# Split last output tile of each projection: PSUM bank assignment for the second token half, across the PE projections, the attention output projection and the DVE residual

A Trainium2 kernel in raw Bass, reviewed for correctness before it was run.

## The reference

~~~python
import math
import jax, jax.numpy as jnp
from jax import lax
import numpy as np
D_MODEL = 1024
BATCH = 1
SEQ = 512
DEPTH = 1
HEAD_DIM = 64
ATTN_SCALE = HEAD_DIM ** -0.5
SWA_Q_HEADS = 8
SWA_KV_HEADS = 2
SWA_GROUP = SWA_Q_HEADS // SWA_KV_HEADS
SWA_WINDOW = 128
SWA_BLOCK = 128
MOBA_HEADS = 8
MOBA_BLOCK = 256
MOBA_TOPK = 3
MOBA_Q_CHUNK = 32
NUM_BUCKETS = 32
MAX_EXACT = NUM_BUCKETS // 2
MAX_DISTANCE = 2048
N_ATTN_HEADS = SWA_Q_HEADS + MOBA_HEADS
SWA_Q_W = SWA_Q_HEADS * HEAD_DIM
SWA_KV_W = SWA_KV_HEADS * HEAD_DIM
MOBA_W = MOBA_HEADS * HEAD_DIM
N_BRANCHES = 2
IN_WIDTHS = (SWA_Q_W, SWA_KV_W, SWA_KV_W, MOBA_W, MOBA_W, MOBA_W, D_MODEL, D_MODEL)
IN_TOTAL = SWA_Q_W + 2 * SWA_KV_W + 3 * MOBA_W + N_BRANCHES * D_MODEL
D_FF = 4 * D_MODEL
N_MOD = 6
RMS_EPS = 1e-6
def rmsnorm(x, g):
    xf = x.astype(jnp.float32)
    y = xf * lax.rsqrt(jnp.mean(xf * xf, axis=-1, keepdims=True) + RMS_EPS)
    return (y * g.astype(jnp.float32)).astype(x.dtype)
def modulate(h, shift, scale):
    return h * (1.0 + scale[:, None, :]) + shift[:, None, :]
def t5_bucket(dist):
    n = jnp.maximum(dist, 0)
    nf = jnp.maximum(n, 1).astype(jnp.float32)
    large = MAX_EXACT + (jnp.log(nf / MAX_EXACT) / math.log(MAX_DISTANCE / MAX_EXACT)
                         * (NUM_BUCKETS - MAX_EXACT)).astype(jnp.int32)
    large = jnp.minimum(large, NUM_BUCKETS - 1)
    return jnp.where(n < MAX_EXACT, n, large)
def swa_attention(q, k, v, sinks, rel_bias):
    B, S = q.shape[0], q.shape[1]
    L = SWA_BLOCK
    nb = S // L
    qb = q.reshape(B, nb, L, SWA_KV_HEADS, SWA_GROUP, HEAD_DIM)
    kb = k.reshape(B, nb, L, SWA_KV_HEADS, HEAD_DIM)
    vb = v.reshape(B, nb, L, SWA_KV_HEADS, HEAD_DIM)
    pad = ((0, 0), (1, 0), (0, 0), (0, 0), (0, 0))
    kk = jnp.concatenate([jnp.pad(kb, pad)[:, :-1], kb], axis=2)
    vv = jnp.concatenate([jnp.pad(vb, pad)[:, :-1], vb], axis=2)
    s = jnp.einsum('bnqhgd,bnkhd->bnhgqk', qb, kk).astype(jnp.float32) * ATTN_SCALE
    i = jnp.arange(L)[:, None] + L
    j = jnp.arange(2 * L)[None, :]
    dist = i - j
    bias = rel_bias[t5_bucket(dist)][..., :SWA_Q_HEADS].astype(jnp.float32)
    bias = bias.transpose(2, 0, 1).reshape(SWA_KV_HEADS, SWA_GROUP, L, 2 * L)
    kabs = jnp.arange(nb)[:, None, None] * L - L + j[None]
    mask = ((dist >= 0) & (dist < SWA_WINDOW))[None] & (kabs >= 0)
    s = jnp.where(mask[None, :, None, None], s + bias, -jnp.inf)
    sink = sinks.astype(jnp.float32).reshape(SWA_KV_HEADS, SWA_GROUP)[None, None, :, :, None, None]
    m = jnp.maximum(jnp.max(s, axis=-1, keepdims=True), sink)
    p = jnp.exp(s - m)
    p = p / (jnp.sum(p, axis=-1, keepdims=True) + jnp.exp(sink - m))
    o = jnp.einsum('bnhgqk,bnkhd->bnqhgd', p.astype(v.dtype), vv)
    return o.reshape(B, S, SWA_Q_HEADS * HEAD_DIM)
def moba_attention(q, k, v, rel_bias):
    B, S = q.shape[0], q.shape[1]
    H = MOBA_HEADS
    MB = MOBA_BLOCK
    nblk = (S + MB - 1) // MB
    Sp = nblk * MB
    k_eff = max(1, min(MOBA_TOPK, nblk - 1))
    padw = ((0, 0), (0, Sp - S), (0, 0), (0, 0))
    q = jnp.pad(q, padw)
    k = jnp.pad(k, padw)
    v = jnp.pad(v, padw)
    qh = q.transpose(0, 2, 1, 3)
    kb = k.reshape(B, nblk, MB, H, HEAD_DIM).transpose(0, 3, 1, 2, 4)
    vb = v.reshape(B, nblk, MB, H, HEAD_DIM).transpose(0, 3, 1, 2, 4)
    kmean = jnp.mean(kb.astype(jnp.float32), axis=3)
    gate = jnp.einsum('bhsd,bhnd->bhsn', qh.astype(jnp.float32), kmean)
    qblk = jnp.arange(Sp) // MB
    past = jnp.arange(nblk)[None, :] < qblk[:, None]
    gate = jnp.where(past, gate, -jnp.inf)
    _, idx = lax.top_k(gate, k_eff)
    valid = jnp.arange(k_eff)[None, :] < qblk[:, None]
    table_b = rel_bias[:, SWA_Q_HEADS:].T.astype(jnp.float32)
    bi = jnp.arange(B)[:, None, None, None]
    hi = jnp.arange(H)[None, :, None, None]
    hi5 = hi[..., None]
    n_chunks = Sp // MOBA_Q_CHUNK
    def chunk_fn(ci):
        start = ci * MOBA_Q_CHUNK
        q_c = lax.dynamic_slice_in_dim(qh, start, MOBA_Q_CHUNK, axis=2)
        idx_c = lax.dynamic_slice_in_dim(idx, start, MOBA_Q_CHUNK, axis=2)
        valid_c = lax.dynamic_slice_in_dim(valid, start, MOBA_Q_CHUNK, axis=0)
        qpos = start + jnp.arange(MOBA_Q_CHUNK)
        own = start // MB
        k_sel = kb[bi, hi, idx_c]
        v_sel = vb[bi, hi, idx_c]
        s_past = jnp.einsum('bhqd,bhqrkd->bhqrk', q_c, k_sel).astype(jnp.float32) * ATTN_SCALE
        kpos_past = idx_c[..., None] * MB + jnp.arange(MB)
        bias_past = table_b[hi5, t5_bucket(qpos[:, None, None] - kpos_past)]
        s_past = jnp.where(valid_c[None, None, :, :, None], s_past + bias_past, -jnp.inf)
        s_past = s_past.reshape(B, H, MOBA_Q_CHUNK, k_eff * MB)
        k_own = lax.dynamic_index_in_dim(kb, own, axis=2, keepdims=False)
        v_own = lax.dynamic_index_in_dim(vb, own, axis=2, keepdims=False)
        s_own = jnp.einsum('bhqd,bhkd->bhqk', q_c, k_own).astype(jnp.float32) * ATTN_SCALE
        dist_own = qpos[:, None] - (own * MB + jnp.arange(MB))[None, :]
        bias_own = table_b[:, t5_bucket(dist_own)]
        s_own = jnp.where(dist_own >= 0, s_own + bias_own, -jnp.inf)
        p = jax.nn.softmax(jnp.concatenate([s_past, s_own], axis=-1), axis=-1)
        p_past = p[..., :k_eff * MB].reshape(B, H, MOBA_Q_CHUNK, k_eff, MB)
        p_own = p[..., k_eff * MB:]
        o = (jnp.einsum('bhqrk,bhqrkd->bhqd', p_past.astype(v_sel.dtype), v_sel)
             + jnp.einsum('bhqk,bhkd->bhqd', p_own.astype(v_own.dtype), v_own))
        return o
    out = lax.map(chunk_fn, jnp.arange(n_chunks))
    out = out.transpose(1, 0, 3, 2, 4).reshape(B, Sp, H * HEAD_DIM)
    return out[:, :S]
def first_inputs(seed: int = 0) -> dict:
    key = jax.random.key(seed)
    ks = jax.random.split(key, 16)
    f32 = jnp.float32
    nrm = lambda k, shape, s: jax.random.normal(k, shape, f32) * s
    return {
        "x": nrm(ks[0], (BATCH, SEQ, D_MODEL), 1.0),
        "c": nrm(ks[1], (BATCH, D_MODEL), 1.0),
        "ada_w": nrm(ks[2], (DEPTH, D_MODEL, N_MOD * D_MODEL), D_MODEL ** -0.5),
        "ada_b": nrm(ks[3], (DEPTH, N_MOD * D_MODEL), 0.02),
        "norm1_g": 1.0 + nrm(ks[4], (DEPTH, D_MODEL), 0.02),
        "norm2_g": 1.0 + nrm(ks[5], (DEPTH, D_MODEL), 0.02),
        "w_in": nrm(ks[6], (DEPTH, D_MODEL, IN_TOTAL), D_MODEL ** -0.5),
        "attn_sinks": nrm(ks[7], (DEPTH, SWA_Q_HEADS), 0.5),
        "rel_bias": nrm(ks[8], (NUM_BUCKETS, N_ATTN_HEADS), 0.5),
        "w_branch_a": nrm(ks[9], (DEPTH, SWA_Q_W, D_MODEL), SWA_Q_W ** -0.5),
        "w_branch_b": nrm(ks[10], (DEPTH, MOBA_W, D_MODEL), MOBA_W ** -0.5),
        "w_out": nrm(ks[11], (DEPTH, D_MODEL, D_MODEL), D_MODEL ** -0.5),
        "w_mlp_in": nrm(ks[12], (DEPTH, D_MODEL, D_FF), D_MODEL ** -0.5),
        "w_mlp_out": nrm(ks[13], (DEPTH, D_FF, D_MODEL), D_FF ** -0.5),
        "final_g": 1.0 + nrm(ks[14], (D_MODEL,), 0.02),
    }
def first_block(x, c, ada_w, ada_b, norm1_g, norm2_g, w_in, attn_sinks, rel_bias,
              w_branch_a, w_branch_b, w_out, w_mlp_in, w_mlp_out, final_g):
    B, S = x.shape[0], x.shape[1]
    offsets = []
    acc = 0
    for w in IN_WIDTHS[:-1]:
        acc += w
        offsets.append(acc)
    cs = jax.nn.silu(c)
    for l in range(DEPTH):
        mod = cs @ ada_w[l] + ada_b[l]
        shift1, scale1, gate1, shift2, scale2, gate2 = jnp.split(mod, N_MOD, axis=-1)
        h = modulate(rmsnorm(x, norm1_g[l]), shift1, scale1)
        proj = h @ w_in[l]
        qa, ka, va, qb, kb, vb, ga, gb = jnp.split(proj, offsets, axis=-1)
        ya = swa_attention(qa.reshape(B, S, SWA_Q_HEADS, HEAD_DIM),
                           ka.reshape(B, S, SWA_KV_HEADS, HEAD_DIM),
                           va.reshape(B, S, SWA_KV_HEADS, HEAD_DIM),
                           attn_sinks[l], rel_bias) @ w_branch_a[l]
        yb = moba_attention(qb.reshape(B, S, MOBA_HEADS, HEAD_DIM),
                            kb.reshape(B, S, MOBA_HEADS, HEAD_DIM),
                            vb.reshape(B, S, MOBA_HEADS, HEAD_DIM),
                            rel_bias) @ w_branch_b[l]
        merged = jax.nn.sigmoid(ga) * ya + jax.nn.sigmoid(gb) * yb
        x = x + gate1[:, None, :] * (merged @ w_out[l])
        h2 = modulate(rmsnorm(x, norm2_g[l]), shift2, scale2)
        y = jnp.square(jax.nn.relu(h2 @ w_mlp_in[l])) @ w_mlp_out[l]
        x = x + gate2[:, None, :] * y
    return rmsnorm(x, final_g)
DEPTH_2 = 2
CHUNK = 64
N_A = DEPTH_2 // 2
N_B = DEPTH_2 - N_A
CONV_WIDTH = 3
N_HEADS = 16
HEAD_DIM_2 = D_MODEL // N_HEADS
D_FF_2 = -(-8 * D_MODEL // (3 * 256)) * 256
Q_BLOCK = 128
LN_EPS = 1e-5
DEEPNORM_ALPHA = (2.0 * DEPTH_2) ** 0.25
DEEPNORM_BETA = (8.0 * DEPTH_2) ** -0.25
def layer_norm(x, g, b):
    xf = x.astype(jnp.float32)
    mu = jnp.mean(xf, axis=-1, keepdims=True)
    var = jnp.mean(jnp.square(xf - mu), axis=-1, keepdims=True)
    y = (xf - mu) * lax.rsqrt(var + LN_EPS) * g + b
    return y.astype(x.dtype)
def modulate_2(x, shift, scale):
    return x * (1.0 + scale[:, None, :]) + shift[:, None, :]
def short_conv_mixer(h, w_in, conv_w, w_out):
    d = h.shape[-1]
    gb, gc, v = jnp.split(h @ w_in, 3, axis=-1)
    u = gc * v
    conv = lax.conv_general_dilated(
        u, conv_w[:, None, :].astype(u.dtype),
        window_strides=(1,), padding=[(CONV_WIDTH - 1, 0)],
        dimension_numbers=("NWC", "WIO", "NWC"), feature_group_count=d)
    return (gb * conv) @ w_out
def shared_kv(x, c, w_ada_kv, b_ada_kv, w_k, w_v, w_f, b_f):
    bsz, s, _ = x.shape
    kv_shift, kv_scale = jnp.split(jax.nn.silu(c) @ w_ada_kv + b_ada_kv, 2, axis=-1)
    h = modulate_2(x, kv_shift, kv_scale)
    k = (h @ w_k).reshape(bsz, s, N_HEADS, HEAD_DIM_2).transpose(0, 2, 1, 3)
    v = (h @ w_v).reshape(bsz, s, N_HEADS, HEAD_DIM_2).transpose(0, 2, 1, 3)
    log_f = jax.nn.log_sigmoid((h @ w_f + b_f).astype(jnp.float32))
    log_fcum = jnp.cumsum(log_f, axis=1).transpose(0, 2, 1)
    return k, v, log_fcum
def forgetting_attention(h, w_q, k, v, log_fcum, w_o):
    bsz, s, d = h.shape
    q = (h @ w_q).reshape(bsz, s, N_HEADS, HEAD_DIM_2).transpose(0, 2, 1, 3) * (HEAD_DIM_2 ** -0.5)
    outs = []
    for i in range(s // Q_BLOCK):
        q0 = i * Q_BLOCK
        kend = q0 + Q_BLOCK
        qb = q[:, :, q0:kend]
        kb = k[:, :, :kend]
        vb = v[:, :, :kend]
        logits = jnp.einsum("bhqd,bhkd->bhqk", qb, kb, preferred_element_type=jnp.float32)
        logits = logits + log_fcum[:, :, q0:kend, None] - log_fcum[:, :, None, :kend]
        qpos = q0 + jnp.arange(Q_BLOCK)
        kpos = jnp.arange(kend)
        logits = jnp.where(kpos[None, :] <= qpos[:, None], logits, -jnp.inf)
        p = jax.nn.softmax(logits, axis=-1)
        outs.append(jnp.einsum("bhqk,bhkd->bhqd", p.astype(vb.dtype), vb))
    o = jnp.concatenate(outs, axis=2).transpose(0, 2, 1, 3).reshape(bsz, s, d)
    return o @ w_o
def swiglu(h, w_gate, w_up, w_down):
    return (jax.nn.silu(h @ w_gate) * (h @ w_up)) @ w_down
def second_inputs(seed: int = 0) -> dict:
    key = jax.random.key(seed)
    ks = jax.random.split(key, 24)
    D, F, H = D_MODEL, D_FF_2, N_HEADS
    nrm = lambda k, shape, scale: jax.random.normal(k, shape, jnp.float32) * scale
    return {
        "x": nrm(ks[0], (BATCH, SEQ, D), 1.0),
        "c": nrm(ks[1], (BATCH, D), 1.0),
        "w_ada": nrm(ks[2], (DEPTH_2, D, N_MOD * D), 0.5 * D ** -0.5),
        "b_ada": nrm(ks[3], (DEPTH_2, N_MOD * D), 0.02),
        "conv_w_in": nrm(ks[4], (N_A, D, 3 * D), D ** -0.5),
        "conv_w": nrm(ks[5], (N_A, CONV_WIDTH, D), CONV_WIDTH ** -0.5),
        "conv_w_out": nrm(ks[6], (N_A, D, D), DEEPNORM_BETA * D ** -0.5),
        "w_ada_kv": nrm(ks[7], (D, 2 * D), 0.5 * D ** -0.5),
        "b_ada_kv": nrm(ks[8], (2 * D,), 0.02),
        "w_k": nrm(ks[9], (D, D), D ** -0.5),
        "w_v": nrm(ks[10], (D, D), DEEPNORM_BETA * D ** -0.5),
        "w_f": nrm(ks[11], (D, H), D ** -0.5),
        "b_f": jax.random.uniform(ks[12], (H,), jnp.float32, 1.0, 5.0),
        "attn_w_q": nrm(ks[13], (N_B, D, D), D ** -0.5),
        "attn_w_o": nrm(ks[14], (N_B, D, D), DEEPNORM_BETA * D ** -0.5),
        "ffn_w_gate": nrm(ks[15], (DEPTH_2, D, F), D ** -0.5),
        "ffn_w_up": nrm(ks[16], (DEPTH_2, D, F), D ** -0.5),
        "ffn_w_down": nrm(ks[17], (DEPTH_2, F, D), DEEPNORM_BETA * F ** -0.5),
        "ln1_g": 1.0 + nrm(ks[18], (DEPTH_2, D), 0.02),
        "ln1_b": nrm(ks[19], (DEPTH_2, D), 0.02),
        "ln2_g": 1.0 + nrm(ks[20], (DEPTH_2, D), 0.02),
        "ln2_b": nrm(ks[21], (DEPTH_2, D), 0.02),
    }
def second_block(x, c, w_ada, b_ada, conv_w_in, conv_w, conv_w_out, w_ada_kv, b_ada_kv,
              w_k, w_v, w_f, b_f, attn_w_q, attn_w_o, ffn_w_gate, ffn_w_up, ffn_w_down,
              ln1_g, ln1_b, ln2_g, ln2_b):
    c_act = jax.nn.silu(c)
    k = v = log_fcum = None
    for l in range(DEPTH_2):
        sh1, sc1, g1, sh2, sc2, g2 = jnp.split(c_act @ w_ada[l] + b_ada[l], N_MOD, axis=-1)
        h = modulate_2(x, sh1, sc1)
        if l < N_A:
            y = short_conv_mixer(h, conv_w_in[l], conv_w[l], conv_w_out[l])
        else:
            if l == N_A:
                k, v, log_fcum = shared_kv(x, c, w_ada_kv, b_ada_kv, w_k, w_v, w_f, b_f)
            j = l - N_A
            y = forgetting_attention(h, attn_w_q[j], k, v, log_fcum, attn_w_o[j])
        x = layer_norm(DEEPNORM_ALPHA * x + g1[:, None, :] * y, ln1_g[l], ln1_b[l])
        h = modulate_2(x, sh2, sc2)
        y = swiglu(h, ffn_w_gate[l], ffn_w_up[l], ffn_w_down[l])
        x = layer_norm(DEEPNORM_ALPHA * x + g2[:, None, :] * y, ln2_g[l], ln2_b[l])
    return x
def setup_inputs(seed=0):
    out = dict(first_inputs(seed))
    for name, value in second_inputs(seed + 1).items():
        if name != "x":
            out[name + "_2"] = value
    return out
def reference(
    x, c, ada_w, ada_b, norm1_g, norm2_g, w_in, attn_sinks, rel_bias, w_branch_a, w_branch_b,
    w_out, w_mlp_in, w_mlp_out, final_g, c_2, w_ada_2, b_ada_2, conv_w_in_2, conv_w_2,
    conv_w_out_2, w_ada_kv_2, b_ada_kv_2, w_k_2, w_v_2, w_f_2, b_f_2, attn_w_q_2, attn_w_o_2,
    ffn_w_gate_2, ffn_w_up_2, ffn_w_down_2, ln1_g_2, ln1_b_2, ln2_g_2, ln2_b_2,
):
    x = first_block(
        x, c, ada_w, ada_b, norm1_g, norm2_g, w_in, attn_sinks, rel_bias, w_branch_a,
        w_branch_b, w_out, w_mlp_in, w_mlp_out, final_g,
    )
    return second_block(
        x, c_2, w_ada_2, b_ada_2, conv_w_in_2, conv_w_2, conv_w_out_2, w_ada_kv_2, b_ada_kv_2,
        w_k_2, w_v_2, w_f_2, b_f_2, attn_w_q_2, attn_w_o_2, ffn_w_gate_2, ffn_w_up_2,
        ffn_w_down_2, ln1_g_2, ln1_b_2, ln2_g_2, ln2_b_2,
    )
_drawn_inputs = setup_inputs
def setup_inputs(seed=0):
    import zlib
    import numpy as np
    out = dict(_drawn_inputs(seed))
    spreads = {}
    factors = {'norm1_g': 8.0,
     'norm2_g': 3.367,
     'attn_sinks': 64.0,
     'final_g': 2.922,
     'b_ada_2': 4.093,
     'w_ada_kv_2': 2.913,
     'b_ada_kv_2': 8.0,
     'w_k_2': 5.517,
     'w_f_2': 8.0,
     'b_f_2': 8.0,
     'attn_w_q_2': 5.52}
    for name, (base, spread) in spreads.items():
        noise = np.random.default_rng([zlib.crc32(name.encode()), seed]).standard_normal(out[name].shape)
        drawn = base * np.exp(spread * noise) if base else spread * noise
        out[name] = __import__('jax').numpy.asarray(drawn.astype(out[name].dtype))
    for name, factor in factors.items():
        out[name] = (out[name] * factor).astype(out[name].dtype)
    return out
~~~

## The kernel before

This version failed with a data race:

~~~text
PsumBankConflict: PSUM bank conflict (core 0): DVE READ(ps) and the earlier PE WRITE(ps) both use PSUM bank 7, partitions 0-31, and nothing orders them: the earlier instruction is PE instruction #1782 and engine DVE is only synchronized with PE instructions through #1770. Two engines may not access one 2048-byte PSUM bank within the same 32-partition quadrant at the same time, reads included and whether or not their bytes overlap (here partitions 0-127 on PE and 0-127 on DVE): the bank is one single-ported RAM per partition and the hardware does not arbitrate. On trn2 the NEFF runs to completion and NRT reports TRAINIUM_NC_ERROR_TYPE_PSUM_COLLISION (NRT_EXEC_COMPLETED_WITH_ERR, code 1004), a colliding read can return corrupted data and a colliding Activation or DVE write is mostly dropped; measured for every pairing of a PE write, an Activation read or write and a DVE read or write in one block, clean across quadrants and across banks. Order the two with a semaphore wait, or put them on different banks. (neuron-cc's scheduler fences such pairs, in a pass concourse does not run; Tile serializes the accesses to each PSUM bank.)
Prior Instruction I-2623 :  PE Matmult out=[dt.float32@ps_set+3840:[[4096, 128], [1, 256]]] in=[dt.float32r@t41_set+3840:[[8192, 128], [1, 256]], dt.float32r@t4_set+1920:[[4096, 128], [1, 128]]] start_tensor_calc=False stop_tensor_calc=True tile_size=(128, 128) tile_position=(0, 0)  update:S[matmul_group_done]++1
[cut]
~~~

Parts that the change does not touch are left out, as marked.

~~~python
import math
from contextlib import ExitStack
import numpy as np
import concourse.bass as bass
from concourse import mybir
F = mybir.dt.float32
R = mybir.dt.float32r
ALU = mybir.AluOpType
ACT = mybir.ActivationFunctionType
P = 128
T = 512
D = 1024
KT = D // P
NEG = -1.0e30
LOW = -3.0e38
RMS_EPS = 1e-6
LN_EPS = 1e-5
ALPHA = math.sqrt(2.0)
QSCALE = 0.125
NW = 2
NRAW = 2
FF1 = 4096
FF2 = 2816
VECS = [("ada_b", 48), ("norm1_g", 8), ("norm2_g", 8), ("final_g", 8), ("b_ada_2", 96), ("b_ada_kv_2", 16),
        ("ln1_g_2", 16), ("ln1_b_2", 16), ("ln2_g_2", 16), ("ln2_b_2", 16), ("conv_w_2", 24)]
VCOL = {}
# ... lines 27 to 30 left out
NV = _n
C_ID, C_ONE, C_MASK, C_HEAD, C_LOW = 0, 128, 256, 768, 784
NC = 786
SKEW = P * 648
ROW = 1024
# ... lines 36 to 54 left out
QA_BANKS = [(6, 7), (0, 4)]
# ... lines 56 to 80 left out
SHAPE = {"A": (4, 512), "B": (8, 256), "C": (2, 1024), "S": (8, 256)}
SLOTS = []
# ... lines 83 to 86 left out
ROLE = {}
# ... lines 88 to 112 left out
AT_BRANCH = len(SLOTS)
# ... lines 114 to 121 left out
AT_MLP = len(SLOTS)
# ... lines 123 to 126 left out
AT_CONV = len(SLOTS)
# ... lines 128 to 132 left out
AT_FFN = len(SLOTS)
plan_ffn2(0)
AT_Q = len(SLOTS)
for _h in range(2):
    plan_a("attn_w_q_2", 0, 512 * _h, 2)
AT_FOX = len(SLOTS)
# ... lines 139 to 141 left out
AT_O = len(SLOTS)
for _g in range(4):
    plan_b("attn_w_o_2", 256 * _g)
AT_LAST = len(SLOTS)
# ... lines 146 to 148 left out
AT_ROLE = {role: n for n, role in ROLE.items()}
BEFORE, UP_BEFORE = {}, {}
# ... lines 151 to 155 left out
PIECED = {0, 1} | set(range(4, 12)) | set(range(AT_FOX + 3, AT_O + 2)) | {
    s + 1 for s in (AT_MLP, AT_CONV, AT_FFN, AT_Q, AT_LAST)}
SEQ = {"causal": ["v0", "t2", "v1", "t3", "+t0", "v2", "+t1", "v3"],
       "swa": ["v0", "v1", "+t0", "v2", "v3", "+t1"]}
LEAD = {"causal": [8, 8, 8, 9, 10, 11, 12, 12], "swa": [10, 11, 12, 12, 12, 13]}
NORM = {"causal": 1, "swa": 0}
OFF = {"causal": [0, 128, 384, 768], "swa": [0, 128, 384, 640]}
TGROUPS = {"causal": [[0], [1], [2], [3]], "swa": [[0, 1], [2, 3]]}
TBASE = {"causal": [0, 512, 896, 1152], "swa": [0, 256, 512, 768]}
TNEED = {"causal": [0, 1, 2, 3], "swa": [0, 0, 1, 1]}
TBLOCKS = {"causal": {j: list(range(j, 4)) for j in range(4)}, "swa": {0: [0, 1], 1: [1, 2], 2: [2, 3], 3: [3]}}
# ... lines 167 to 245 left out
ACT_MOVES = {1: {"score": 2.5, "t": -1.5, "norm": 1.5, "out": 2.5, "evac": -3.5, "piece": -3.5},
             2: {"score": 2.5, "t": -1.5, "out": 1.5, "evac": 5.5, "piece": 5.5}}
DVE_MOVES = {1: {"score": -2.5, "out": 3.5, "norm": -1.5},
# ... lines 249 to 253 left out
ADA = []
# ... lines 255 to 257 left out
ADA_STREAM = len(ADA)
# ... lines 259 to 262 left out
ADA_OF = {j[2]: n for n, j in enumerate(ADA)}
def ada_columns(col0, n):
    return [ADA_OF[c] for c in range(col0, col0 + n, 2)]
ADA_PARTS = [("branch", AT_BRANCH, AT_MLP - 4, AT_MLP, 1.25, 2), ("mlp", AT_MLP, AT_MLP + 28, AT_CONV, 1.6, 3),
             ("conv", AT_CONV, AT_CONV + 11, AT_FFN - 2, 1.2, 3)]
ADA_SUMS, ADA_LOADS, ADA_REST, ADA_BUF = {}, {}, {}, {}
# ... lines 269 to 288 left out
FIRST_ADA = [_j + 4 * _w for _j in range(4) for _w in range(2)]
for _j in FIRST_ADA:
    ADA_BUF[_j] = ("start", _j)
def build(nc, a, out_t, scratch):
    with ExitStack() as ctx:
        names = [0]
        def sb(stack, shape, dt):
            names[0] += 1
            return stack.enter_context(nc.sbuf_tensor(f"t{names[0]}", [P] + shape, dt))
        banks = ctx.enter_context(nc.psum_tensor("ps", [P, 8 * T], F))
# ... lines 299 to 301 left out
        WH = sb(ctx, [NW, 2048], R)
        WL = sb(ctx, [NW, 2048], R)
# ... lines 304 to 322 left out
        with ExitStack() as outer:
# ... lines 324 to 329 left out
            with ExitStack() as ph:
                MG = sb(ph, [2, KT, T], R)
# ... lines 332 to 341 left out
        with ExitStack() as ph:
            ada_mem["conv"] = [sb(ph, [2048], F)[:, :] for _ in range(3)]
            norm_mem["n4"] = norm_memory(ph)
            YC = sb(ph, [2, KT, T], R)
# ... lines 346 to 366 left out
        with ExitStack() as ph:
            Q2 = sb(ph, [16, T], R)
            with ExitStack() as inner:
                KVt = sb(inner, [12288], R)
                pt2 = sb(inner, [2, 1280], R)
                QF = [sb(inner, [T], R) for _ in range(2)]
# ... lines 373 to 384 left out
            short7 = sb(ph, [2, 2, T], R)
            g7_b, u7_b, s7_b = (sb(ph, [1024], F)[:, :] for _ in range(3))
            p7_b, u347_b = (sb(ph, [w], F)[:, :] for w in (256, 512))
            m.append(sb(ph, [T], F)[:, :])
            norm_mem["n7"] = dict(acc=m[0], rs=m[1], sq=m[2:4], dsum=m[4], s=m[5])
        def ada_buffer(j):
            part, i = ADA_BUF[j]
            return ada_mem[part][i]
        def halves(t):
            return t[:, 0, :, :], t[:, 1, :, :]
        ident = cst[:, C_ID:C_ID + P]
        ones = cst[:, C_ONE:C_ONE + P]
        hmask = cst[:, 2 * P:2 * P + 16]
        upper, lower = cst[0:32, 2 * P + 16:2 * P + 17], cst[0:32, 2 * P + 17:2 * P + 18]
        rmse, lne = cols[:, 1:2], cols[:, 2:3]
        cA, cB, cC, cD, cE, cF = (cols[:, 8 + 8 * i:16 + 8 * i] for i in range(6))
        col4 = cols[:, 56:64]
        X = [x_t[:, k, :] for k in range(KT)]
        HH = halves(H_t)
        hq = halves(KVt[:, 0:8192].rearrange("p (s k n) -> p s k n", s=2, k=KT))
        xf = x_t[:, :, :].rearrange("p k n -> p (k n)")
        cs_first = banks[:, T:3 * T]
        blocks = [slice(i * P, (i + 1) * P) for i in range(4)]
        token_halves = [slice(0, 256), slice(256, T)]
        skew, table = scratch["skew"], scratch["table"]
        x_keep = scratch["x"][:, :].rearrange("(kt p) n -> p kt n", p=P)
        sp_b = [xf[:, 0:1280], xf[:, 1280:2560]]
        bias_b = [xf[:, 2560:3072], xf[:, 3072:3584]]
        vt_b = X[7]
        AF = xf[:, 2560:3072]
        z1, z2, z3 = (xf[0:32, 512 * i:512 * (i + 1)] for i in range(3))
        fr = xf[0:32, 3072:3584]
        e1 = xf[0:32, 3584:4096]
        maskT = xf[:, 3584:4096]
        fF = xf[0:32, 1536:2048]
        fhi = KVt[:, 8704:9216]
        KV2 = [KVt[:, 6144 * i:6144 * (i + 1)] for i in range(2)]
        def k_view(b):
            return b[:, 0:4096].rearrange("p (s h n) -> p s h n", s=2, h=4)
        def v_view(b):
            return b[:, 4096:6144].rearrange("p (s t n) -> p s t n", s=2, t=4)
        def forget_cols(t):
            return t.rearrange("p (k a n) -> p k a n", k=KT, a=2)
        gate_cols = wfr[:, :].rearrange("p (k a n) -> p k a n", k=KT, a=1).broadcast_to([P, KT, 2, 16])
        h_all = {0: h4_all, 1: h6_all}
        hidden_t, turned_t, turned_f, sums_t = {0: AC5, 1: AC7}, {0: TT5, 1: TT7}, {0: T5_f, 1: T7_f}, {0: SS5, 1: SS7}
        gate_b, up_b, spare_b = {0: g5_b, 1: g7_b}, {0: u5_b, 1: u7_b}, {0: s5_b, 1: s7_b}
        first_b, part_b = {0: p5_b, 1: p7_b}, {0: u345_b, 1: u347_b}
        def hidden_of(l, f):
# ... lines 434 to 517 left out
        def signals(text):
            return [Signal(ctx.enter_context(nc.semaphore(n))) for n in text.split()]
# ... lines 520 to 552 left out
        def stage_end(on, s, *engines):
            for e in () if on.counting else engines:
                on.wait_ge(ends[e, s], "end", s)
        ends = {}
        def at_end(e, s, signal):
            ends[e, s] = signal
            signal.also("end", s)
        def program_pe(pe, on):
            slot, freed = [0], {}
            def take(kind, w, r0, c0):
                n = slot[0]
                assert SLOTS[n] == (kind, w, r0, c0), (n, SLOTS[n], kind, w, r0, c0)
                slot[0] += 1
                return n
            def claim(b):
                for signal, event in freed.pop(b, ()):
                    on.wait_ge(signal, *event)
            def mm3(o, wh, wl, xh, xl, first, last):
                pe.matmul(o, wh, xh, start=first, stop=False)
                pe.matmul(o, wh, xl, start=False, stop=False)
                return pe.matmul(o, wl, xh, start=False, stop=last)
            def of_h(site):
                return lambda k: (HH[0][:, k, :], HH[1][:, k, :], [(lows_of(site), (site, k))])
            def highs_first(s, n, src, bset, name):
                hi, lo = slot_view(WH, n), slot_view(WL, n)
                for kt in range(4):
                    xh, xl, ready = src(kt)
                    on.wait_ge(a_hi, name, kt)
                    for i in range(4):
                        if kt == 0:
                            claim(4 * bset + i)
                        pe.matmul(psum[4 * bset + i][:, :], hi[:, kt, blocks[i]], xh, start=kt == 0, stop=False)
                    for i in range(4):
                        pe.matmul(psum[4 * bset + i][:, :], lo[:, kt, blocks[i]], xh, start=False, stop=False)
                    for signal, event in ready:
                        on.wait_ge(signal, *event)
                    for i in range(4):
                        ins = pe.matmul(psum[4 * bset + i][:, :], hi[:, kt, blocks[i]], xl, start=False, stop=False)
                ins.then_inc(mm.sem, mm.up("slot", n))
            def of_tile(t, name, *more):
                return lambda k: (t[:, 0, k, :], t[:, 1, k, :], [(d_lo, (name, *more, k))])
            def gemm_a(w, r0, c0, nslots, src, bset, key, frees, last="i", mid=None, first=None, normed=None, halved=False):
                for s in range(nslots):
                    n = take("A", w, r0 + 512 * s, c0)
                    slot_lo(on, n)
                    if normed and not s:
                        highs_first(s, n, src, bset, normed)
                        continue
                    hi, lo = slot_view(WH, n), slot_view(WL, n)
                    final = s == nslots - 1
                    def tile(i, kt, begin, end, t=slice(0, T)):
                        xh, xl, ready = src(kt)
                        for signal, event in ready:
                            on.wait_ge(signal, *event)
                        if kt == 0:
                            claim(4 * bset + i)
                        c = blocks[i]
                        return mm3(psum[4 * bset + i][:, t], hi[:, kt % 4, c], lo[:, kt % 4, c], xh[:, t], xl[:, t], begin, end)
                    ks = range(4 * s, 4 * s + 4)
                    if final and last == "i":
                        for i in range(4):
                            if i == 3 and halved:
                                for h, t in enumerate(token_halves):
                                    for kt in ks:
                                        ins = tile(i, kt, kt == 0, kt == ks[3] and (nslots == 1 or h == 1), t)
                                    ins.then_inc(mm.sem, mm.up(*key, i, h))
                                mm.also(*key, i)
                            else:
                                for kt in ks:
                                    ins = tile(i, kt, kt == 0, kt == ks[3])
                                ins.then_inc(mm.sem, mm.up(*key, i))
                            if i == 3:
                                mm.also("slot", n)
                            freed[4 * bset + i] = frees(i)
                            if i == 1 and mid:
                                mid()
                    else:
                        for kt in ks:
                            for i in range(4):
                                ins = tile(i, kt, kt == 0, final and kt == ks[3])
                                if final and kt == ks[3]:
                                    ins.then_inc(mm.sem, mm.up(*key, i))
                                    freed[4 * bset + i] = frees(i)
                            if kt == 2 and first:
                                first()
                        if not final:
                            ins.then_inc(mm.sem, mm.up("slot", n))
                        else:
                            mm.also("slot", n)
            def norm_shift(site, spare, signal, *event):
                claim(spare)
                on.wait_ge(signal, *event)
                pe.matmul(psum[spare][:, :], ones, X[0], start=True, stop=True).then_inc(mm.sem, mm.up(site, "shift"))
                freed[spare] = [(a_norm, (site, "shift"))]
            def idle_products(n):
                claim(6)
                for _ in range(n):
                    pe.matmul(psum[6][:, 0:256], ident, cst[:, 0:256], start=True, stop=True)
            def norm_finish(site, layer, acc, rs_last):
                m = norm_mem[site]
                q, d, r = psum[3], psum[7], psum[5]
                idle = site != "n1"
                claim(3)
                if layer:
                    if idle:
                        idle_products(3)
                    claim(1)
                    for i, c in enumerate(blocks):
                        on.wait_ge(acc, "dsum", site, i // 2)
                        ins = pe.matmul(psum[1][:, i:i + 1], m["dsum"][:, c], ones[:, 0:1], start=True, stop=True)
                    ins.then_inc(mm.sem, mm.up(site, "means"))
                    freed[1] = [(a_norm, (site, "squared"))]
                    for i, c in enumerate(blocks):
                        on.wait_ge(acc, "acc", site, 7, i // 2)
                        ins = pe.matmul(q[:, i:i + 1], m["acc"][:, c], ones[:, 0:1], start=True, stop=True)
                    ins.then_inc(mm.sem, mm.up(site, "sums"))
                    claim(7)
                    pe.matmul(d[:, :], ones, m["dsum"], start=True, stop=True).then_inc(mm.sem, mm.up(site, "mean"))
                    freed[7] = [(d_norm, (site, "centred", 7))]
                else:
                    on.wait_ge(acc, "acc", site, 6 if idle else 7)
                    for i, c in enumerate(blocks):
                        ins = pe.matmul(q[:, i:i + 1], m["acc"][:, c], ones[:, 0:1], start=i == 0, stop=not idle,
                                        skip_group_check=True)
                    if idle:
                        idle_products(1)
                        for i, c in enumerate(blocks):
                            on.wait_ge(a_norm, site, "sq", 7, i // 2)
                            ins = pe.matmul(q[:, i:i + 1], m["sq"][0][:, c], ones[:, 0:1], start=False, stop=True,
                                            skip_group_check=True)
                    ins.then_inc(mm.sem, mm.up(site, "sums"))
                    if idle:
                        idle_products(1)
                freed[3] = [(a_norm, (site, "root"))]
                claim(5)
                on.wait_ge(d_norm, site, "recip")
                for i, c in enumerate(blocks):
                    ins = pe.matmul(r[:, c], col4[:, i:i + 1].broadcast_to([P, P]), ident, start=True, stop=True)
                ins.then_inc(mm.sem, mm.up(site, "rs"))
                freed[5] = [(d_norm, (site, rs_last, 7))]
                if idle and site != "n7":
                    idle_products(4)
            def score(st, h, i, bank):
                hd = heads[st][h]
                k0, _, N = score_span(hd, i)
                tok, kr = blocks[i], slice(k0, k0 + N)
                claim(bank)
                on.wait_ge(d_lo, *hd["qt"])
                on.wait_ge(d_lo, *hd["kt"])
# ... lines 702 to 713 left out
                pe.matmul(o, q[:, tok], hd["k"][1][:, kr], start=False, stop=True).then_inc(mm.sem, mm.up("score", st, h, i))
                freed[bank] = [(d_soft, ("top", st, h, i))]
            def transposes(st, h, g, bank):
                hd = heads[st][h]
                claim(bank)
                for n, (i, col) in enumerate(group_blocks(hd["kind"], g)):
                    if i == 3:
                        on.wait_ge(a_exp, "scaled", st, h, 3)
# ... lines 722 to 724 left out
                ins.then_inc(mm.sem, mm.up("turned", st, h, g))
                freed[bank] = [(d_lo, ("pt", st, h, g))]
            def weighted(st, h, j):
                hd = heads[st][h]
                kind, bank = hd["kind"], 4 + h % 2
                n, b0 = len(TBLOCKS[kind][j]) * P, TBASE[kind][j]
                if j == 0:
                    claim(bank)
                    for event in hd["vt"]:
                        on.wait_ge(d_lo, *event)
# ... lines 735 to 741 left out
                if j == 3:
                    freed[bank] = [(d_lo, ("out", st, h))]
            def job_frees(name, i):
                if name in ("qa0", "qa1", "qb0", "qb1"):
# ... lines 746 to 748 left out
                if name[0] == "g":
                    return [(a_evac, ("gate", 2 * int(name[1]) + i))]
                if name[-2] == "k":
                    return [(d_lo, (name, 2 * i + 1))]
                return [(d_lo, (name, i))]
            def job_unit(name, n, i, u, bank, site):
# ... lines 755 to 759 left out
                if u == 0:
                    claim(bank)
                if name[-2:-1] == "v" and name != "kva":
                    half, tok = u // 4, blocks[2 * i + u // 4]
                    o = psum[bank][:, 256 * half:256 * half + 256]
                    for kt in (2 * (u % 4), 2 * (u % 4) + 1):
                        on.wait_ge(lows_of(site), site, kt)
                        ins = mm3(o, HH[0][:, kt, tok], HH[1][:, kt, tok], hi[:, kt, :], lo[:, kt, :], kt == 0, kt == 7)
                else:
                    on.wait_ge(lows_of(site), site, u)
                    ins = mm3(psum[bank][:, :], hi[:, u, blocks[i]], lo[:, u, blocks[i]], HH[0][:, u, :], HH[1][:, u, :],
                              u == 0, u == 7)
                if u == 7:
                    ins.then_inc(mm.sem, mm.up("job", n, i))
                    freed[bank] = job_frees(name, i)
                    if i == 1:
                        mm.also("slot", n)
            def o_unit(n, k, kt, bank, t=slice(0, T)):
                if kt == 0:
                    slot_lo(on, n)
                    claim(bank)
                for h in (2 * kt, 2 * kt + 1):
                    on.wait_ge(d_lo, "out", 2, h)
                c = blocks[k % 2]
                return mm3(psum[bank][:, t], slot_view(WH, n)[:, kt, c], slot_view(WL, n)[:, kt, c], Q2[:, 2 * kt, t],
                           Q2[:, 2 * kt + 1, t], kt == 0, kt == 7)
            def o_tile(n, k, kts, bank):
                if k == 7:
                    for h, t in enumerate(token_halves):
                        for kt in kts:
                            ins = o_unit(n, k, kt, bank, t)
                        ins.then_inc(mm.sem, mm.up("op", k, h))
                    mm.also("op", k)
                    mm.also("slot", n)
                    freed[bank] = [(x_res, ("op", k))]
                    return
                for kt in kts:
                    ins = o_unit(n, k, kt, bank)
                if kts[-1] == 7:
                    ins.then_inc(mm.sem, mm.up("op", k))
                    if k % 2:
                        mm.also("slot", n)
                    freed[bank] = [(x_res, ("op", k))]
            def attention(st, site, tiles_done, turns_done):
                tile, turn, scored = [tiles_done], [turns_done], [0]
                for step in stage_steps[st]:
                    what = step[0]
                    if what == "take":
                        n = step[1]
                        assert slot[0] == n
                        slot[0] += 1
                    elif what == "unit":
                        (name, n), i, u = step[1:]
                        if name == "o":
                            o_unit(n, i, u, 6 + i)
                            continue
                        job_unit(name, n, i, u, 6 + tile[0] % 2, site)
                        tile[0] += u == 7
                    elif what == "score":
                        score(st, step[1], step[2], scored[0] % 2)
# ... lines 820 to 827 left out
            on.wait_ge(d_cols, "neg")
            for i, bank in enumerate((0, 4)):
                pe.matmul(psum[bank][0:16, :], tb33[0:33, :], hot[0:33, T * i:T * (i + 1)], start=True, stop=True).then_inc(
                    mm.sem, mm.up("row", i))
                freed[bank] = [(a_evac, ("row", i))]
            freed[1] = freed[2] = [(a_evac, ("cs", 1)), (d_ada, ("sum", 7))]
            on.wait_ge(cst_in, "landed")
            norm_finish("n1", False, d_norm, "times")
            at_end("pe", 0, mm)
            claim(3)
            for _ in range(4):
                pe.matmul(psum[3][:, 0:256], ident, cst[:, 0:256], start=True, stop=True)
# ... lines 840 to 845 left out
            for i in range(2):
                for u in range(8):
                    job_unit("kva", 2, i, u, (3, 7)[i], "h1")
            claim(2)
            on.wait_ge(a_evac, "vt")
            for j in range(4):
                ins = pe.transpose(psum[2][:, blocks[j]], vt_b[:, blocks[j]], ident)
            ins.then_inc(mm.sem, mm.up("vt"))
            freed[2] = [(d_lo, ("va", 0))]
            attention(1, "h1", 6, 1)
            at_end("pe", 1, mm)
# ... lines 857 to 860 left out
            for hf in range(2):
# ... lines 862 to 865 left out
                gemm_a("w_branch_b", 0, 512 * hf, 1, of_b, 1, ("yb", hf), lambda i, hf=hf: [(d_evac, ("yb", hf, i))])
            mm.also("end of h1")
            for hf in range(2):
                gemm_a("w_out", 0, 512 * hf, 2, of_tile(MG, "mg"), hf, ("wo", hf),
                       lambda i, hf=hf: [(x_res, ("wo", 4 * hf + i))], "i" if hf else "k", halved=hf == 1)
            norm_finish("n2", False, d_norm, "times")
            at_end("pe", 2, mm)
            for f in range(8):
                end = f == 7
                gemm_a("w_mlp_in", 0, 512 * f, 2, of_h("h2"), 0, ("mi", f), lambda i, f=f: [(a_evac, ("mi", f, i))],
                       normed=None if f else "h2")
                for hf in range(2):
                    gemm_a("w_mlp_out", 512 * f, 512 * hf, 1,
                           lambda k, f=f: (AC3[f % 2][:, 0, k % 4, :], AC3[f % 2][:, 1, k % 4, :], [(d_lo, ("act", f, k % 4))]),
                           hf if end else 1 - hf, ("mo", f, hf),
                           lambda i, f=f, hf=hf: [(x_res, ("mo", f, 4 * hf + i))], "i" if hf else "k", halved=end and hf == 1)
                mm.also("used", "act", f)
            mm.also("end of h2")
            norm_finish("n3", False, d_norm, "times")
            at_end("pe", 3, mm)
            for hf in range(2):
# ... lines 887 to 889 left out
                gemm_a("conv_w_in_2", 0, 512 * hf, 2, of_h("h3"), hf, ("gb2", hf), lambda i, hf=hf: [(d_evac, ("gb2", hf, i))])
            mm.also("end of h3")
            for hf in range(2):
                gemm_a("conv_w_out_2", 0, 512 * hf, 2, of_tile(YC, "yc"), hf, ("co", hf),
                       lambda i, hf=hf: [(x_res, ("co", 4 * hf + i))], halved=hf == 1)
            norm_finish("n4", True, d_norm, "times")
            at_end("pe", 4, mm)
            def seven_products(n):
# ... lines 898 to 901 left out
                TT, SS = turned_t[l], sums_t[l]
# ... lines 903 to 1013 left out
        def kv_free(on, name):
            if name in ("k0", "v0"):
                on.wait_ge(mm, "sum", 1, 7, 3)
            elif name in ("fk0", "fv0"):
                on.wait_ge(mm, "end", "q")
            elif name in ("fk1", "fv1"):
                on.wait_ge(mm, "end", "q")
                on.wait_ge(d_fox, "sum rows")
            elif name in ("fk2", "fv2", "fk3", "fv3"):
# ... lines 1023 to 1066 left out
        HALVES = {s: [(f"h{s[1]}", k) for k in range(KT)] for s in ("n1", "n2", "n3", "n4", "n6")}
        HALVES["n5"] = [("hq", k) for k in range(KT)] + [("h5", k) for k in range(KT)]
        HALVES_OF = {"hq": hq}
        H_FREE = {"h2": "end of h1", "h3": "end of h2", "h4": "end of h3", "h5": "end of h4"}
# ... lines 1071 to 1075 left out
        LAST_POOL = [5, 6, 7]
        LAST_ORDER = [0, 1, 5, 2, 6, 3, 4, 7]
        last_g, last_b = vec8("ln2_g_2", 1), vec8("ln2_b_2", 1)
        def program_act(act, on):
# ... lines 1080 to 1160 left out
            def evacuate(name, n, i, bank):
                if name[0] == "q":
                    queries(name[:2], 2 * int(name[2]) + i, bank, "job", n, i)
                elif name[0] == "g":
                    k = 2 * int(name[1]) + i
                    on.wait_ge(mm, "job", n, i)
                    act.activation(sg_b[k], psum[bank][:, :], ACT.Copy).then_inc(a_evac.sem, a_evac.up("gate", k))
                elif name[-2] == "k":
                    kv_free(on, name)
# ... lines 1170 to 1258 left out
            for hf in range(2):
# ... lines 1260 to 1265 left out
                else:
                    for i in range(4):
                        on.wait_ge(a_evac, "gate", i)
                        act.activation(sg_b[i], sg_b[i], ACT.Sigmoid).then_inc(a_evac.sem, a_evac.up("ga", 0, i))
                take(1)
# ... lines 1271 to 1473 left out
        def program_dve(dve, on):
# ... lines 1475 to 1479 left out
            def convert_half(n, half):
                s = slice(1024 * half, 1024 * half + 1024)
                on.wait_ge(w_hi, "slot", n)
                ins = dve.tensor_tensor(WL[:, n % NW, s], raw[:, n % NRAW, s], WH[:, n % NW, s].bitcast(F), ALU.subtract)
                if half:
                    ins.then_inc(w_lo_d.sem, w_lo_d.up("slot", n))
            def ada_sum(j):
                on.wait_ge(ada_landed(j), "landed", j)
                which, col = ADA[j][3], ADA[j][2]
                on.wait_ge(d_ada, "silu", which)
                if j >= ADA_STREAM and not which:
                    on.wait_ge(a_evac, "cs", 1)
                cs = cs_first if j < ADA_STREAM else csb[which][:, :]
# ... lines 1493 to 1500 left out
            def take(count, sums=True):
                for _ in range(count):
                    n = slot[0]
                    slot[0] += 1
                    if n + 1 < len(SLOTS) and n + 1 not in PIECED:
                        convert(n + 1)
                    if sums:
                        sums_at(n)
            def silu(which, *parts):
                on.wait_ge(a_norm, "silu", which)
                w = D // len(parts)
                for i, b in enumerate(parts):
                    c = csb[which][:, w * i:w * (i + 1)]
                    ins = dve.tensor_tensor(c, c, b[:, 0:w], ALU.mult)
# ... lines 1515 to 1520 left out
            def fold(name, A, B, v_shift, v_scale, g, b, *mod):
                on.wait_ge(d_cols, "mod", *mod)
                dve.scalar_tensor_tensor(out=A, in0=mod8(v_scale), scalar=1.0, in1=g, op0=ALU.add, op1=ALU.mult)
                if b is None:
                    dve.tensor_copy(B, mod8(v_shift)).then_inc(d_cols.sem, d_cols.up("fold", name))
                    return
                dve.scalar_tensor_tensor(out=B, in0=mod8(v_scale), scalar=1.0, in1=b, op0=ALU.add, op1=ALU.mult).then_inc(
                    d_cols.sem, d_cols.up("scale", name))
                on.wait_ge(d_cols, "scale", name)
                dve.tensor_tensor(B, B, mod8(v_shift), ALU.add).then_inc(d_cols.sem, d_cols.up("fold", name))
            def scaled_cols(name, A, B, g, b, *x_done):
                on.wait_ge(*x_done)
                dve.tensor_scalar(A, g, ALPHA, None, ALU.mult)
                dve.tensor_scalar(B, b, ALPHA, None, ALU.mult).then_inc(d_cols.sem, d_cols.up("x", name))
            def residual(k, bank, gate, mod, event, *before):
                on.wait_ge(*before)
                on.wait_ge(d_cols, "mod", mod)
                on.wait_ge(mm, *event)
                return dve.scalar_tensor_tensor(out=X[k], in0=psum[bank][:, :], scalar=gate, in1=X[k], op0=ALU.mult,
                                                op1=ALU.add)
            def last_tile(site, layer, bank, gate, mod, event, key, *x_done):
                m = norm_mem[site]
                on.wait_ge(*x_done)
                on.wait_ge(d_cols, "mod", mod)
                for h, t in enumerate(token_halves):
                    x = X[7][:, t]
                    on.wait_ge(mm, *event, h)
                    dve.scalar_tensor_tensor(out=x, in0=psum[bank][:, t], scalar=gate, in1=x, op0=ALU.mult,
                                             op1=ALU.add).then_inc(x_res.sem, x_res.up(*key, h))
                    if layer:
                        on.wait_ge(x_res, *key, h)
                        on.wait_ge(p_sum, "dsum", site, 6)
                        dve.tensor_tensor(m["dsum"][:, t], m["dsum"][:, t], x, ALU.add).then_inc(
                            d_norm.sem, d_norm.up("dsum", site, h))
                        on.wait_ge(a_norm, site, "sq", 7, h)
                        on.wait_ge(d_norm, "acc", site, 6)
                        dve.tensor_tensor(m["acc"][:, t], m["acc"][:, t], m["sq"][0][:, t], ALU.add).then_inc(
                            d_norm.sem, d_norm.up("acc", site, 7, h))
                x_res.also(*key)
            def add(site, k):
                m = norm_mem[site]
                on.wait_ge(a_norm, site, "sq", k)
                if k > 1:
                    on.wait_ge(d_norm, "acc", site, k - 1)
                dve.tensor_tensor(m["acc"], m["acc"], m["sq"][(k - 1) % 2], ALU.add).then_inc(
                    d_norm.sem, d_norm.up("acc", site, k))
            def shift(site, *before):
                on.wait_ge(a_norm, site, "shift")
                for k in range(KT):
                    on.wait_ge(*before[k])
                    dve.tensor_tensor(X[k], X[k], norm_mem[site]["s"], ALU.subtract).then_inc(
                        d_norm.sem, d_norm.up(site, "shifted", k))
# ... lines 1573 to 1640 left out
            def score(st, h, i, bank):
# ... lines 1642 to 1655 left out
                on.wait_ge(sink_in, "landed")
                dve.tensor_scalar(neg[:, i:i + 1], mx[:, i:i + 1], hd["sink"] if hd["sink"] is not None else LOW, -1.0,
                                  ALU.max, ALU.mult).then_inc(d_soft.sem, d_soft.up("neg", st, h, i))
            def normalise(st, h):
                mx, neg, sm, es, rs = stats(h)
                if heads[st][h]["sink"] is not None:
                    on.wait_ge(a_exp, "sink", st, h)
                    dve.tensor_tensor(sm, sm, es, ALU.add).then_inc(d_soft.sem, d_soft.up("total", st, h))
# ... lines 1664 to 1704 left out
            def two_columns(j):
# ... lines 1706 to 1711 left out
                dve.scalar_tensor_tensor(out=cA[:, s], in0=mods[:, r], scalar=1.0, in1=vec8("norm1_g")[:, s], op0=ALU.add,
                                         op1=ALU.mult).then_inc(d_cols.sem, d_cols.up("fold", "h1", j))
            def times(*ks):
                for k in ks:
                    dve.tensor_tensor(X[k], X[k], psum[5][:, :], ALU.mult).then_inc(d_norm.sem, d_norm.up("n1", "times", k))
# ... lines 1717 to 1873 left out
            def ffn2(l, site, mod, x_before, before):
                V = 6 + 6 * l
# ... lines 1876 to 1895 left out
                def first(n):
                    on.wait_ge(a_evac, "first product", n)
                    on.wait_ge(mm, "product", n, 6)
                    if ROLE[n][1] == "up":
                        on.wait_ge(a_hi, "act2", l, *(ROLE[UP_BEFORE[n]][2:] if UP_BEFORE[n] is not None else (0, 3)))
                    dve.tensor_tensor(joined(n)[:, 0:512].rearrange("p (a n) -> p a n", a=2), doubled(first_b[l]),
                                      two_regions(bank_set(n), 1, 2), ALU.add).then_inc(d_join.sem, d_join.up("first", n))
# ... lines 1903 to 1915 left out
                def times_gate(n):
                    f, p = ROLE[n][2:]
                    on.wait_ge(d_join, "fourth", n)
                    on.wait_ge(a_evac, "silu", AT_ROLE[l, "gate", f, p])
                    dve.tensor_tensor(joined(n), joined(n), gate_b[l], ALU.mult).then_inc(
                        d_evac.sem, d_evac.up("times", n))
# ... lines 1922 to 1936 left out
                def down(f, k, bank):
# ... lines 1938 to 1943 left out
                    residual(k, bank, mcol(V + 5, k), mod, ("dn", l, f, k // 4, k % 4), *last).then_inc(
                        x_res.sem, x_res.up("dn", l, f, k))
                def shifts(*ks):
                    on.wait_ge(a_norm, site, "shift")
                    for k in ks:
# ... lines 1949 to 2049 left out
            at_end("dve", "q", d_lo)
            on.wait_ge(mm, "end", "q")
            take(1)
            evacuate("fk0", 0, 6)
# ... lines 2054 to 2060 left out
            dve.scalar_tensor_tensor(out=z3, in0=z3, scalar=2.0, in1=e1, op0=ALU.add, op1=ALU.mult).then_inc(
                d_fox.sem, d_fox.up("gate"))
            on.wait_ge(d_fox, "gate")
            dve.scalar_tensor_tensor(out=z1, in0=z1, scalar=0.0, in1=z3, op0=ALU.min, op1=ALU.subtract).then_inc(
                d_fox.sem, d_fox.up("log"))
# ... lines 2066 to 2124 left out
        def program_pool(pool, on):
# ... lines 2126 to 2323 left out
            pool.memset(z2, 1.0).then_inc(p_fox.sem, p_fox.up("one"))
            on.wait_ge(d_fox, "gate")
            pool.dma_start(maskT, a["consts"][:, C_MASK:C_MASK + T]).then_inc(mask_in.sem, mask_in.up("landed", by=16))
            stage_end(on, "q", "pe", "act", "dve")
# ... lines 2328 to 2353 left out
        def program_sp(sp, on):
# ... lines 2355 to 2412 left out
            take(AT_BRANCH - 1)
            on.wait_ge(mm, "end", 1)
            for hf in range(2):
                k0 = 4 * hf
# ... lines 2417 to 2466 left out
def kernel(**inputs):
# ... lines 2468 to 2483 left out
    arrays["b_f"] = np.ascontiguousarray(np.tile(g["b_f_2"].reshape(16, 1), (2, 1)))
# ... lines 2485 to 2495 left out
    for n, v in arrays.items():
        feeds[f"in_{n}"] = v
        aps[n] = nc.dram_tensor(f"in_{n}", v.shape, mybir.dt.from_np(v.dtype), kind="ExternalInput").ap()
    out_t = nc.dram_tensor("out_t", (D, T), F, kind="ExternalOutput").ap()
    scratch = {"table": nc.dram_tensor("bias_rows", (16, ROW), F, kind="Internal").ap(),
               "skew": nc.dram_tensor("skew", (16, SKEW), F, kind="Internal").ap(),
               "x": nc.dram_tensor("x_keep", (D, T), F, kind="Internal").ap()}
# ... lines 2503 to 2506 left out
~~~

## The change

The last output tile of each residual projection is computed in two 256-token halves, so that DVE can start the residual and norm of the first half while PE is still working on the second. Both halves used to share one PSUM bank, so DVE's read of the first half met PE's writes of the second. The second half now goes to its own bank, `LAST_BANK = 2`, with its own claim and release. Each half becomes a separate accumulation group from its first K-tile, and `last_tile` reads the matching bank.

~~~diff
--- before.py
+++ after.py
@@ -405,8 +405,9 @@
         xf = x_t[:, :, :].rearrange("p k n -> p (k n)")
         cs_first = banks[:, T:3 * T]
         blocks = [slice(i * P, (i + 1) * P) for i in range(4)]
         token_halves = [slice(0, 256), slice(256, T)]
+        LAST_BANK = 2
         skew, table = scratch["skew"], scratch["table"]
         x_keep = scratch["x"][:, :].rearrange("(kt p) n -> p kt n", p=P)
         sp_b = [xf[:, 0:1280], xf[:, 1280:2560]]
         bias_b = [xf[:, 2560:3072], xf[:, 3072:3584]]
@@ -599,25 +600,30 @@
                         highs_first(s, n, src, bset, normed)
                         continue
                     hi, lo = slot_view(WH, n), slot_view(WL, n)
                     final = s == nslots - 1
-                    def tile(i, kt, begin, end, t=slice(0, T)):
+                    def tile(i, kt, begin, end, h=None):
                         xh, xl, ready = src(kt)
                         for signal, event in ready:
                             on.wait_ge(signal, *event)
                         if kt == 0:
-                            claim(4 * bset + i)
+                            claim(LAST_BANK if h else 4 * bset + i)
                         c = blocks[i]
-                        return mm3(psum[4 * bset + i][:, t], hi[:, kt % 4, c], lo[:, kt % 4, c], xh[:, t], xl[:, t], begin, end)
+                        if h is not None:
+                            t = token_halves[h]
+                            return mm3(psum[LAST_BANK if h else 4 * bset + i][:, t], hi[:, kt % 4, c], lo[:, kt % 4, c],
+                                       xh[:, t], xl[:, t], begin, end)
+                        return mm3(psum[4 * bset + i][:, :], hi[:, kt % 4, c], lo[:, kt % 4, c], xh, xl, begin, end)
                     ks = range(4 * s, 4 * s + 4)
                     if final and last == "i":
                         for i in range(4):
                             if i == 3 and halved:
-                                for h, t in enumerate(token_halves):
+                                for h in range(2):
                                     for kt in ks:
-                                        ins = tile(i, kt, kt == 0, kt == ks[3] and (nslots == 1 or h == 1), t)
+                                        ins = tile(i, kt, kt == 0, kt == ks[3], h)
                                     ins.then_inc(mm.sem, mm.up(*key, i, h))
                                 mm.also(*key, i)
+                                freed[LAST_BANK] = frees(i)
                             else:
                                 for kt in ks:
                                     ins = tile(i, kt, kt == 0, kt == ks[3])
                                 ins.then_inc(mm.sem, mm.up(*key, i))
@@ -628,8 +634,12 @@
                                 mid()
                     else:
                         for kt in ks:
                             for i in range(4):
+                                if halved and i == 3:
+                                    tile(i, kt, kt == 0, False, 0)
+                                    ins = tile(i, kt, kt == 0, False, 1)
+                                    continue
                                 ins = tile(i, kt, kt == 0, final and kt == ks[3])
                                 if final and kt == ks[3]:
                                     ins.then_inc(mm.sem, mm.up(*key, i))
                                     freed[4 * bset + i] = frees(i)
@@ -785,14 +795,15 @@
                            Q2[:, 2 * kt + 1, t], kt == 0, kt == 7)
             def o_tile(n, k, kts, bank):
                 if k == 7:
                     for h, t in enumerate(token_halves):
+                        b = LAST_BANK if h else bank
                         for kt in kts:
-                            ins = o_unit(n, k, kt, bank, t)
+                            ins = o_unit(n, k, kt, b, t)
                         ins.then_inc(mm.sem, mm.up("op", k, h))
+                        freed[b] = [(x_res, ("op", k))]
                     mm.also("op", k)
                     mm.also("slot", n)
-                    freed[bank] = [(x_res, ("op", k))]
                     return
                 for kt in kts:
                     ins = o_unit(n, k, kt, bank)
                 if kts[-1] == 7:
@@ -1544,9 +1555,9 @@
                 on.wait_ge(d_cols, "mod", mod)
                 for h, t in enumerate(token_halves):
                     x = X[7][:, t]
                     on.wait_ge(mm, *event, h)
-                    dve.scalar_tensor_tensor(out=x, in0=psum[bank][:, t], scalar=gate, in1=x, op0=ALU.mult,
+                    dve.scalar_tensor_tensor(out=x, in0=psum[LAST_BANK if h else bank][:, t], scalar=gate, in1=x, op0=ALU.mult,
                                              op1=ALU.add).then_inc(x_res.sem, x_res.up(*key, h))
                     if layer:
                         on.wait_ge(x_res, *key, h)
                         on.wait_ge(p_sum, "dsum", site, 6)
~~~

## The check

The check is the build for the chip, then a run in the instruction-level simulator with its race detector on. The run must end, and the outputs must be finite and agree with the reference within bounds. The ways it can end:

A. it passes
B. a data race: two accesses to the same memory (SBUF, PSUM or DRAM) that nothing orders, a PSUM bank conflict among them
C. a semaphore race: a wait that different increments can meet, or an increment or clear that is not ordered with a wait and can change what the wait sees
D. deadlock or hang: instructions wait on each other for ever, whether the build finds the cycle, the simulator stops, or the run times out
E. NaN or inf turns up in an output or on the way
F. wrong values: finite, but they differ from the reference by more than the check allows
G. a read of memory that was never written or still holds another tile's data, or an access out of bounds
H. the build refuses the kernel: no space, an operand or instruction that the hardware rules do not allow, or a check of the builder such as low-precision accumulation
I. the chip stops the program with an error

## The review, before the run

**The reported conflict.** DVE's half-0 read was ordered only after PE #1770. PE went on to #1782, which is 12 more matmuls (4 K-tiles × 3) into the other half of bank 7. Half 1 now goes to `psum[LAST_BANK if h else 4 * bset + i][:, t]`. While DVE reads bank 7, PE writes bank 2. The Trainium skill's PSUM page says different banks do not collide. Closed.

**Writer and reader agree.** Half 1 is written to columns 256:512 of bank 2. `last_tile` reads `psum[LAST_BANK if h else bank][:, t]` after `on.wait_ge(mm, *event, h)`. `h` equal to 0 or None falls through to the old bank. Safe.

**Accumulation groups.**
- `w_out` and `conv_w_out_2` have two slots. Slot 0 takes the else branch, whose new lines issue both halves with `start` at kt 0 and no stop.
- Slot 1 continues kt 4..7 with `begin` False and stops each half at kt 7. The regions of start and continuation are identical.
- `w_mlp_out` with f=7 has one slot, so each half starts at kt 0 and stops at kt 3.
- A start in bank 2 clears that bank's written bits, but the older group there is finished and drained. Safe.

**Increments.** The `continue` skips only the `final` increment, and every visible `halved` call uses `last="i"`, so that increment is never due there. `ins` is the half-1 matmul at kt 3, so the "slot" increment still sits on the slot's last PE instruction. The counts for `(*key, 3, 0)` and `(*key, 3, 1)` are unchanged.

**Bank 2 before the claim.**
- In all three visible `gemm_a` uses, hf=0 runs with bset 0 and leaves `freed[2]` on the x_res event of tile 2. `claim(2)` at kt 0 waits for it.
- With nslots=2 there is no second claim at kt 4..7, and none is needed.

**Bank 2 afterwards.** `freed[LAST_BANK] = frees(i)` gives the x_res event of tile 7, which `x_res.also(*key)` defines after half 1. `norm_finish` uses banks 1, 3, 5, 6 and 7, not 2. The next user in the MLP, `highs_first`, claims bank 2.

**New PE→DVE dependence.**
- PE in slot w2 (hf=1, s=0) now waits for residual 2, which needs only the hf=0 matmuls from w0 and w1.
- DVE would have to convert w4 before residual 2 to close a cycle, because `WH` has two buffers and w4 needs w2 finished. Converting w2 or w3 needs only w0 or w1.
- The ordinary take/residual order does not close the cycle, though that DVE section is not shown. A stall is likely, a deadlock unlikely.
- In the MLP the wait falls in the final slot, with more slack.

**`o_tile`.** `o_unit` claims at kt 0 for both banks, and each half has its own start and stop. `freed[b]` is set inside the loop. If k=7 had been given bank 2, half 1 would wait on its own `("op", 7)` and hang. The call sites are hidden. Units 0 and 1 use banks 6 and 7.

**Least trusted: the second block's FFN down projection.**
- The DVE keys `("dn", l, f, k // 4, k % 4)` match `gemm_a`, which would carry the fix.
- A kind "C" slot (2 × 1024) for the 256-wide remainder cannot pass `take("A", …)`. If that hidden path produces the last tile with both halves in one bank, DVE would read bank 2 and get wrong data.
- A `norm_shift` whose spare is bank 2 is serialised by claims, unless it falls inside an open two-slot group. The visible two-slot halved calls pass neither `mid` nor `first`.

**Other checks.** Dropping the `[:, 0:T]` slice is equivalent. `LAST_BANK` is defined before any program runs. `cs_first` occupies banks 1 and 2 only at the start, and its release is recorded on both. The arithmetic is unchanged. The earlier run stopped at the first halved tile, so the later norms with halves were not exercised in it.

A 0.69, B 0.10, C 0.02, D 0.08, E 0.01, F 0.06, G 0.02, H 0.02, I 0.00

Forecast: A.

## The result

The version passed the check.

## Why

**What the earlier run decides.** The refused write is `out=[dt.float32@ps_set+3840:[[4096, 128], [1, 256]]]`. Since 3840 = 7·512 + 256, it fills columns 256 to 511 of bank 7, the second half of a tile 3. DVE was ordered after PE #1770, and the write is #1782. Twelve matmuls are four K-tiles times the three in `mm3`, so the gap is exactly half 1 of the final slot. The wait for half 0 worked; PE kept writing the same bank while DVE read it. Disjoint columns do not help, as the message says.

**The read of half 0.** Half 1 is now issued to `psum[LAST_BANK if h else 4 * bset + i][:, t]`. In the visible calls with `halved`, `bset` is 1, so half 0 stays in bank 7 and half 1 goes to bank 2. `last_tile` reads `psum[LAST_BANK if h else bank][:, t]` after `on.wait_ge(mm, *event, h)`, so each read follows its own half. A DVE line left at `bank` would have read, for half 1, columns 256 to 511 of bank 7, which half 1 no longer fills (not run).

**Bank 2 on entry.** The hf=0 call runs with `bset` 0 and leaves its tile 2 in bank 2, to be read by DVE. Its entry `freed[4 * bset + i] = frees(i)` names that residual, and `claim(LAST_BANK if h else 4 * bset + i)` at kt 0 waits for it. Claiming bank 7 for both halves would have let PE write bank 2 with no wait for that read, which invites another bank conflict (not run).

**Accumulation over two slots.** For `w_out` and `conv_w_out_2`, slot 0 issues both halves: `tile(i, kt, kt == 0, False, 0)`, then the same with 1. Slot 1 continues each over the same columns and stops it at kt 7. The Trainium skill's PSUM page says that a first matmul clears the written bits of its whole bank in the quadrants it touches. Two such groups opened in one bank would make half 0's kt 1 overwrite its kt 0 sum. Separate banks make the interleaved starts sound. Keeping slot 0 at full width would have left half 1's first four K-tiles in bank 7 while bank 2, still holding tile 2's sums, received only the last four and without a claim (not run).

**Bank 2 on exit.** `freed[LAST_BANK] = frees(i)` names the residual of tile 7, reached only after both halves through `x_res.also(*key)`. After `w_out`, the next visible user of bank 2 is `highs_first`, which claims it. It first waits on `a_hi`, so losing the entry might not have raced; nothing above tests that.

**Counts.** Besides the full-width `tile` call that the two half calls replace, the `continue` in slot 0 skips only code that runs when `final` is true. `ins` is then half 1 at kt 3, so the `"slot"` increment stays on the slot's last matmul. The events `(*key, 3, 0)` and `(*key, 3, 1)` are signalled once each, as before.

**The attention output.** `o_tile` picks `b = LAST_BANK if h else bank`, `o_unit` claims it at kt 0, and `freed[b]` is recorded per half. Had tile 7's own bank been 2, half 1 would have claimed an entry that waits on its own residual.

**Not settled.** The pass covers the whole kernel, so the new wait of PE on residual 2 closes no cycle. The DVE lines that would show by how much, and the second block's last FFN path, are left out above. That the refused matmul belongs to `w_out` rather than `conv_w_out_2` is inferred from code order; both inputs have rows of 8192.

## On a chip

By the Trainium skill's PSUM page, accesses to different banks ran clean on trn2, so the split itself should carry over to silicon. No chip run is shown: the numbers on the chip and whether the earlier start of half 0 saves time remain open.

## The review in hindsight

The review forecast the pass. The deciding step was to turn the message's gap of 12 into "4 K-tiles × 3", which showed that the conflict was the second half written behind the first half's read. It then followed bank 2 through its whole life: the `freed[2]` entry from hf=0, `claim(2)` at kt 0, the read chosen by the same expression in `last_tile`, and the release through `x_res.also(*key)`.

It also checked that slot 0 was split as well as slot 1 ("The regions of start and continuation are identical"), which is the least obvious part of the change. It looked for a cycle in the new dependence on residual 2 and left a sensible chance for it, since the DVE order there is left out.

One point is thin: it closed the accumulation question with the older group in bank 2 being finished. It did not say that two interleaved starts are sound only because the halves have separate banks.

## What to carry to other kernels

When one engine is to read some columns of a PSUM bank while PE still writes other columns in the same 32-partition quadrants, waiting for the columns read is not enough, since disjoint columns of one bank still collide: put the rest in another bank, or wait for PE's last write there. When a tile is split over two banks, check every K-slot from the first matmul on, because a group must start and continue in the same bank, and a group's start clears the bits of any group still open in the same bank and quadrants. For the borrowed bank, find the previous reader, the claim that waits for it, the reader's new bank expression and the release for the next user.
